# A change to a kernel

A Trainium2 kernel in raw Bass. Each change is traced through the code before it is run; then its result is given, and at the end why.

## The inputs

From the reference program:

~~~python
D_MODEL = 1024
BATCH = 1
SEQ = 256
DEPTH = 2
CHUNK = 64
EXPAND = 2
D_INNER = EXPAND * D_MODEL
POOL_WINDOWS = (2, 4, 8, 16)
N_POOL_GROUPS = len(POOL_WINDOWS)
POOL_GROUP = D_INNER // N_POOL_GROUPS
HGRN_HEAD_DIM = 128
HGRN_HEADS = D_INNER // HGRN_HEAD_DIM
N_MIXERS = 2
N_POOL_LAYERS = (DEPTH + 1) // 2
N_HGRN_LAYERS = DEPTH // 2
EPS = 1e-6
DEPTH_2 = 1
GRID_W = 64
CTX_LEN = 256
HEAD_DIM = 64
ATT_W = D_MODEL // 2
NA_HEADS = ATT_W // HEAD_DIM
NA_ROWS_MAX = 8
NA_COLS = 16
NA_QCOLS = 16
SG_W = D_MODEL // 4
SG_GROUPS = 4
SG_CHUNK = 128
CV_W = D_MODEL // 4
CV_GROUPS = 4
CV_KERNEL = 31
MIX_W = ATT_W + SG_W + CV_W
N_IN = 3 * ATT_W + 2 * SG_W + 2 * CV_W
D_FF = 256 * ((8 * D_MODEL // 3 + 255) // 256)
FFN_KERNEL = 3
NEG_INF = -1e30
_drawn_inputs = setup_inputs
def setup_inputs(seed=0):
    out = dict(first_inputs(seed))
    for name, value in second_inputs(seed + 1).items():
        if name != "x":
            out[name + "_2"] = value
    return out
def setup_inputs(seed=0):
    import zlib
    import numpy as np
    out = dict(_drawn_inputs(seed))
    spreads = {}
    factors = {'norm1_g_2': 5.311,
     'na_rpb_2': 8.0,
     'sg_norm_g_2': 8.0,
     'sg_norm_b_2': 24.314,
     'sg_b_2': 4.881,
     'cv_b_2': 64.0,
     'cv_norm_g_2': 57.764,
     'cv_norm_b_2': 180.524,
     'norm2_g_2': 3.556,
     'ffn_conv_b_2': 23.274}
    for name, (base, spread) in spreads.items():
        noise = np.random.default_rng([zlib.crc32(name.encode()), seed]).standard_normal(out[name].shape)
        drawn = base * np.exp(spread * noise) if base else spread * noise
        out[name] = __import__('jax').numpy.asarray(drawn.astype(out[name].dtype))
    for name, factor in factors.items():
        out[name] = (out[name] * factor).astype(out[name].dtype)
    return out
~~~

## The kernel

This version passes the check below. Parts that the changes do not touch are left out, as marked.

~~~python
from contextlib import ExitStack, contextmanager
import concourse.bass as bass
from concourse import mybir
P = 128
TOK = 256
D = 1024
KD = D // P
INNER = 2048
KI = INNER // P
HEADS = KI
ATT = 512
NA_HEADS = 8
DFF = 2816
KF = DFF // P
GRID = 64
TAPS = 31
SLAB = 4096
EPS = 1e-6
LEVELS = 8
F32 = mybir.dt.float32
F32R = mybir.dt.float32r
U8 = mybir.dt.uint8
I32 = mybir.dt.int32
ALU = mybir.AluOpType
ACT = mybir.ActivationFunctionType
AX_X = mybir.AxisListType.X
PE_, ACT_, DVE_, POOL_, SP_ = "PE", "ACT", "DVE", "POOL", "SP"
class Signal:
    def __init__(self, nc, stack, name):
        self.sem = stack.enter_context(nc.semaphore(name))
        self.count = 0
        self.offset = 0
        self.all = None
    def on(self, instruction, k=1):
        instruction.then_inc(self.sem, k)
        self.count += k
        return (self.sem, self.offset + self.count)
def build(nc, h, out):
    stack = ExitStack()
    with stack:
        _build(nc, h, out, stack)
def _build(nc, h, out, stack):
    pe, act, dve, pool, sp = nc.tensor, nc.scalar, nc.vector, nc.gpsimd, nc.sync
    stack.enter_context(nc.allow_non_contiguous_dma(reason="short rows of parameters"))
    base = (nc.sbuf_base + 63) // 64 * 64
    top = [base]
    def at(offset, name, shape, dt=F32):
        return nc.alloc_sbuf_tensor_at(name, [P] + shape, dt, offset=offset)
    def size(shape, dt):
        n = 1
        for x in shape:
            n *= x
        return (n * (1 if dt == U8 else 4) + 31) // 32 * 32
    def fixed(name, shape, dt=F32):
        t = at(top[0], name, shape, dt)
        top[0] += size(shape, dt)
        return t
    class Region:
        def __init__(self, nbytes):
            self.start, self.end = top[0], top[0] + nbytes
            top[0] = self.end
            assert self.end <= nc.sbuf_usable_end, (self.end, nc.sbuf_usable_end)
            self.next = self.start
        def restart(self, skip=0):
            self.next = self.start + skip
        def new(self, name, shape, dt=F32):
            t = at(self.next, name, shape, dt)
            self.next += size(shape, dt)
            assert self.next <= self.end, (name, self.next - self.end)
            return t
# ... lines 71 to 73 left out
    XT = fixed("XT", [KD, TOK])
    XH = fixed("XH", [KD, TOK], F32R)
    XL = fixed("XL", [KD, TOK], F32R)
# ... lines 77 to 79 left out
    sel8 = fixed("sel8", [15])
# ... lines 81 to 88 left out
    rstd = fixed("rstd", [2, TOK])
    eps = fixed("eps", [2])
    stats = fixed("stats", [2, 8])
    soft = fixed("soft", [2, 4])
    rM = Region(2 * KF * TOK * 4)
    rR = Region(nc.sbuf_usable_end - top[0])
    acc = [stack.enter_context(nc.psum_tensor(f"acc{b}", [P, 512], F32)) for b in range(4)]
    misc = [stack.enter_context(nc.psum_tensor(f"misc{b}", [P, 512], F32)) for b in range(4)]
    def sig(name):
        return Signal(nc, stack, name)
# ... lines 99 to 103 left out
    acc_free = [sig(f"acc_free{b}") for b in range(4)]
    V, A, G, T = (sig(n) for n in ("vector_step", "scalar_step", "pool_step", "tensor_step"))
    step_of = {V: dve, A: act, G: pool, T: pe}
    chains = (V, A, G, T)
    def wait(eng, *tokens):
        for t in tokens:
            if t is not None:
                eng.wait_ge(t[0], t[1])
    def v(f, *after, **k):
        wait(dve, *after)
        return V.on(f())
    def a(f, *after):
        wait(act, *after)
        return A.on(f())
    def g(f, *after):
        wait(pool, *after)
        return G.on(f())
    def latest(chain):
        return (chain.sem, chain.offset + chain.count)
    @contextmanager
    def loop(passes, **per):
        each = [per.get(n, 0) for n in "VAGT"]
        before = [c.count for c in chains]
        with nc.Fori(0, passes) as i:
            for c, n, k in zip(chains, each, before):
                c.offset, c.count = i * n + k, 0
            yield i
            got = [c.count for c in chains]
        for c, n, k in zip(chains, each, before):
            c.offset, c.count = 0, k + n * passes
        assert got == each, f"steps counted in a pass: {got}, stated: {each}"
    def earlier(token, steps):
        return (token[0], token[1] - steps)
    def view(t, offset, *dims):
        whole = t[:, :] if len(t.shape) == 2 else t[:, :, :]
        return bass.AP(whole.tensor, offset, [list(whole.ap[0])] + [list(d) for d in dims])
    def load(pair, j, src, first=False):
        if not first:
            for done in (lo_done, lo_pool):
                sp.wait_ge(done.sem, 2 * pair + j + 1)
        parts = src if isinstance(src, list) else [src]
        k, n = parts[0].shape[1], sum(part.shape[2] for part in parts)
        dst, c = raw[j][:, 0:k * n].rearrange("p (k n) -> p k n", k=k), 0
        for part in parts:
            wide = part.shape[2]
            sp.dma_start(dst[:, :, c:c + wide], part).then_inc(raw_in[j].sem, 64 * wide // n)
            c += wide
    def split(pair, j, tiles_before, width=SLAB):
        act.wait_ge(raw_in[j].sem, 64 * pair + 64)
        if tiles_before is not None:
            act.wait_ge(tile_done.sem, tiles_before)
        half, part = width // 2, width // 8 * 3
        for c in (slice(0, half), slice(half, width)):
            act.activation(w_hi[j][:, c], raw[j][:, c], ACT.Copy).then_inc(hi_done.sem, 1)
        for eng, halves_done, c, done in ((pool, 1, slice(0, part), lo_pool), (dve, 2, slice(part, width), lo_done)):
            eng.wait_ge(hi_done.sem, 4 * pair + 2 * j + halves_done)
            eng.tensor_tensor(w_lo[j][:, c], raw[j][:, c], w_hi[j][:, c].bitcast(F32),
                              ALU.subtract).then_inc(done.sem, 1)
    def weights(j, k, skip=0, n=None):
        n = SLAB // k if n is None else n
        return [w[j][:, 0:n * k].rearrange("p (k n) -> p k n", k=k) for w in (w_hi, w_lo)]
    def slab_ready(pair, j):
        for done in (lo_done, lo_pool):
            pe.wait_ge(done.sem, 2 * pair + j + 3)
    def project(q, b, w, cols, X, K, ready=None):
        pe.wait_ge(acc_free[b].sem, q + 1)
        (wh, wl), (xh, xl) = w, X
        o = acc[b][:, 0:TOK]
        for k in range(K):
            if ready:
                wait(pe, ready[k])
            pe.matmul(o, wh[:, k, cols:cols + P], xh[:, k, :], start=k == 0, stop=False)
            pe.matmul(o, wh[:, k, cols:cols + P], xl[:, k, :], start=False, stop=False)
            m = pe.matmul(o, wl[:, k, cols:cols + P], xh[:, k, :], start=False, stop=k == K - 1)
        m.then_inc(tile_done.sem, 1)
    def project_tokens(q, b, w, cols, width, X, K, half, at_col=0, first=True, last=True):
        if first:
            pe.wait_ge(acc_free[b].sem, q + 1)
        (wh, wl), (xh, xl) = w, X
        o = acc[b][:, at_col:at_col + width]
        ts = slice(half * P, half * P + P)
        for k in range(K):
            pe.matmul(o, xh[:, k, ts], wh[:, k, cols:cols + width], start=k == 0, stop=False)
            pe.matmul(o, xh[:, k, ts], wl[:, k, cols:cols + width], start=False, stop=False)
            m = pe.matmul(o, xl[:, k, ts], wh[:, k, cols:cols + width], start=False, stop=k == K - 1)
        if last:
            m.then_inc(tile_done.sem, 1)
    def complete(eng, q, b):
        eng.wait_ge(tile_done.sem, 4 * q + b + 1)
    def freed(q, b, instruction):
        instruction.then_inc(acc_free[b].sem, 1)
        return (acc_free[b].sem, q + 2)
    def rows(w, k):
        return w.rearrange("(k p) n -> p k n", k=k)
# ... lines 198 to 201 left out
    w_hgrn_out = rows(h["hgrn_w_out"][0], KI)
# ... lines 203 to 206 left out
    w_ada = rows(h["ada_w_2"][0], KD)
    def pool_in(grp, gate):
        return w_pool_in[:, :, bass.ds(grp * 512 + gate * INNER, 512)]
    def pool_grp(grp):
        return w_grp[bass.ds(grp, 1)].rearrange("a (k p) n -> p (a k) n", k=4)
    def out_slab(w, n):
        return w[:, :, bass.ds(n * 256, 256)]
    def head_slab(i, j):
        n = 2 * i + j
        both = (3 - j) * INNER + i * 2 * P
        return [w_hgrn_in[:, :, bass.ds(c, wide)] for c, wide in
                ((n * P, P), (n * P + INNER, P), (both, 2 * P))]
    def up_slab(n):
        return [w_up[:, :, bass.ds(n * 256 + m * DFF, 256)] for m in range(2)]
    def down_slab(n):
        return w_down[:, :, bass.ds(n * P, P)]
# ... lines 223 to 233 left out
    SQ = rM.new("SQ", [KD, TOK])
# ... lines 235 to 253 left out
    def param(name, i=0, n=1):
        t, r, k = place[name]
        if isinstance(i, int):
            return table[t][:, r + i:r + i + n]
        return table[t][:, bass.ds(i + r, n)]
# ... lines 259 to 266 left out
    sel_ok = v(lambda: dve.memset(sel8[:, 7:8], 1.0))
# ... lines 268 to 273 left out
    for l in range(7):
        B = 1 << l
# ... lines 276 to 283 left out
    for n in range(4):
        w = 2 << n
        for half, (c0, c1) in enumerate(((0, 256), (256, 384))):
# ... lines 287 to 289 left out
            b3 = g(lambda: pool.affine_select(out=bb, in_=bb, compare_op=ALU.is_ge, fill=0.0, base=w - 1,
                                              pattern=[[-1, c1 - c0]], channel_multiplier=1), b2)
    def roots(X, sq, ready, bank, *free):
        for k in range(KD):
            t = ready[k]
            if X is not None:
                t = a(lambda: act.activation(sq[:, k, :], X[:, k, :], ACT.Square, bias=0.0), t)
            wait(pe, t, *(free if k == 0 else ()))
            m = pe.matmul(misc[bank][:, 0:TOK], ones[:, :], sq[:, k, :], start=k == 0, stop=k == KD - 1)
        t = T.on(m)
        a(lambda: act.activation(eps[:, 1:2], eps[:, 0:1], ACT.Sqrt, bias=0.0), eps_ok)
        t = a(lambda: act.activation(rstd[:, 1, :], misc[bank][:, 0:TOK], ACT.Sqrt, bias=eps[:, 0:1], scale=1.0 / D), t)
        return v(lambda: dve.reciprocal(rstd[:, 0, :], rstd[:, 1, :]), t)
    def normed(X, xn, gain_of, ready):
        return [v(lambda: dve.scalar_tensor_tensor(out=xn[:, k, :], in0=X[:, k, :], scalar=gain_of(k),
                                                   in1=rstd[:, 0, :], op0=ALU.mult, op1=ALU.mult), ready)
                for k in range(KD)]
    def norm_in(X, xn, hi, lo, gain_of, shift_of, ready):
        rounded, done = [], []
        for k in range(KD + 2):
# ... lines 310 to 321 left out
    def turn_in(src, dst, arrived, frees):
        wait(pe, arrived, *frees)
        done = []
        for n, (half, kq) in enumerate(((0, 0), (1, 0), (0, 4), (1, 4))):
            for k in range(4):
                m = pe.transpose(misc[n][:, k * P:k * P + P],
                                 src[:, half, (kq + k) * P:(kq + k + 1) * P], ident[:, :])
            t = T.on(m)
            done.append(v(lambda: dve.tensor_copy(
                dst[:, kq:kq + 4, half * P:half * P + P],
                misc[n][:, :].rearrange("p (k t) -> p k t", k=4)), t))
        return [done[1 + 2 * (k // 4)] for k in range(KD)]
# ... lines 334 to 362 left out
    MH = rM.new("MH", [KF, TOK], F32R)
    ML = rM.new("ML", [KF, TOK], F32R)
    def ada_load(eng, chunk, n, *after):
        wait(eng, *after)
        eng.dma_start(ada_raw[n][:, :, :], w_ada[:, 4 * n:4 * n + 4, bass.ds(chunk * 512, 512)])\
            .then_inc(s_ada[n].sem, 16)
    def ada(turn, accs, free):
        read, summed = [], {}
# ... lines 371 to 384 left out
    def ada_sum(accs, *after):
        wait(pe, *after)
        for m in accs:
            for n in range(4):
                ins = pe.matmul(misc[1][:, 4 * m + n:4 * m + n + 1], ada_acc[:, m, n * P:n * P + P],
                                ones[:, 0:1], start=True, stop=True)
        return T.on(ins)
    def ada_store(m, chunk, summed):
        tb, r, _ = place["ada_b_2"]
        d, bias = (mod, mod_ctx, mod)[m][:, bass.ds(chunk * 4, 4)], table[tb][:, bass.ds(chunk * 4 + r, 4)]
        return v(lambda: dve.tensor_tensor(d, misc[1][:, 4 * m:4 * m + 4], bias, ALU.add), summed)
    W8 = [weights(j, 8) for j in range(2)]
    W4 = [weights(j, 4, n=512) for j in range(2)]
    W16 = [weights(j, 16) for j in range(2)]
    W22 = [weights(j, KF, n=P) for j in range(2)]
    X = (XH, XL)
    split(0, 0, None)
    split(0, 1, None)
    r0 = param("hgrn_lower_bounds", 0, KI)
    r1 = param("hgrn_lower_bounds", KI, KI)
    t = v(lambda: dve.tensor_tensor(lb[:, 2, :], r0, r1, ALU.max), par_ok)
    v(lambda: dve.tensor_tensor(lb[:, 0, :], r0, lb[:, 2, :], ALU.subtract), t)
    t = v(lambda: dve.tensor_tensor(lb[:, 1, :], r1, lb[:, 2, :], ALU.subtract))
    t = a(lambda: act.activation(lb[:, 0:2, :], lb[:, 0:2, :], ACT.Exp, bias=0.0), t)
    t = v(lambda: dve.tensor_tensor(lb[:, 2, :], lb[:, 0, :], lb[:, 1, :], ALU.add), t)
    t = v(lambda: dve.reciprocal(lb[:, 2, :], lb[:, 2, :]), t)
    v(lambda: dve.tensor_tensor(lb[:, 3, :], lb[:, 0, :], lb[:, 2, :], ALU.mult), t)
    t = v(lambda: dve.tensor_tensor(lb[:, 1, :], lb[:, 1, :], lb[:, 2, :], ALU.mult), t)
    t = v(lambda: dve.tensor_tensor(lb[:, 0, :], lb[:, 3, :], lb[:, 1, :], ALU.add), t)
    t = v(lambda: dve.tensor_tensor(lb[:, 0, :], lb[:, 0, :], lb[:, 3, :], ALU.subtract), t)
    lb_ok = v(lambda: dve.tensor_scalar(lb[:, 1, :], lb[:, 0, :], -1.0, 1.0, ALU.mult, ALU.add), t)
    silu_ok = a(lambda: act.activation(silu_c[:, :], param("c_2", 0, 16), ACT.Silu, bias=0.0), par_ok)
    wait(pe, xn_ok[-1], band_ok)
    wait(dve, silu_ok)
    v(lambda: dve.memset(ada_acc[:, 2, :], 0.0))
    def pool_group(i, e):
        grp, q, turn = 2 * i + e, 6 * i + 3 * e, 4 * i + 2 * e
        for n, src in enumerate((pool_in(grp, 0), pool_in(grp, 1), pool_grp(grp))):
            u = 3 * e + n
            if n == 2:
                for b in range(2):
                    ada_load(sp, grp, b, (V.sem, latest(V)[1] - 4 * (1 - b)))
            load(3 * i + u // 2, u % 2, src)
        step = [(3 * i + (3 * e + n) // 2, (e + n) % 2) for n in range(3)]
        ahead = [(3 * i + (3 * e + n + 2) // 2, (e + n) % 2) for n in range(3)]
        slab_ready(*step[0])
        for b in range(4):
            project_tokens(q, b, W8[step[0][1]], (b // 2) * 256, 256, X, KD, b % 2)
        read = ada(turn, (0, 1), latest(T))
        wait(act, latest(T))
        for b in range(4):
            complete(act, q, b)
            f = (b // 2) * 256
            freed(q, b, act.activation(v_tok[:, b % 2, f:f + 256], acc[b][:, 0:256], ACT.Copy))
        split(*ahead[0], 4 * q + 4, 4 * 512)
        slab_ready(*step[1])
        pools = []
        for b in range(4):
            project(q + 1, b, W8[step[1][1]], b * P, X, KD)
            for f in ((0, 1), (2, 3), (), ())[b]:
                wait(pe, *((acc_free[n].sem, q + 2) for n in (2 * (f // 2), 2 * (f // 2) + 1)))
                o = misc[2 + f // 2][:, (f % 2) * TOK:(f % 2) * TOK + TOK]
                pe.matmul(o, v_tok[:, 0, f * P:f * P + P], band[:, bass.ds(grp, 1), 0:TOK],
                          start=True, stop=False)
                m = pe.matmul(o[:, P:TOK], v_tok[:, 1, f * P:f * P + P], band[:, bass.ds(grp, 1), TOK:384],
                              start=False, stop=True)
                if f % 2:
                    pools.append(T.on(m))
        summed = ada_sum((0, 1, 2), read[1])
        for n in range(2):
            pt = misc[2 + n][:, :].rearrange("p (k t) -> p k t", k=2)
            t = a(lambda: act.activation(p_hi[:, 2 * n:2 * n + 2, :], pt, ACT.Copy), pools[n])
            ada_load(act, 4 + grp, n, read[n])
            p_ok = v(lambda: dve.tensor_tensor(p_lo[:, 2 * n:2 * n + 2, :], pt,
                                               p_hi[:, 2 * n:2 * n + 2, :].bitcast(F32), ALU.subtract), t)
        wait(act, p_ok)
        for b in range(4):
            complete(act, q + 1, b)
            freed(q + 1, b, act.activation(sg[:, b, :], acc[b][:, 0:TOK], ACT.Silu, bias=0.0))
        ada_store(2, 3 + grp, summed)
        ada_store(0, grp, summed)
        ada_store(1, grp, summed)
        split(*ahead[1], 4 * q + 8)
        slab_ready(*step[2])
        wait(pe, p_ok)
        for b in range(4):
            project(q + 2, b, W4[step[2][1]], b * P, (p_hi, p_lo), 4)
        rounded = []
        for b in range(5):
            if b < 4:
                wait(dve, (acc_free[b].sem, q + 3))
                complete(dve, q + 2, b)
                t = freed(q + 2, b, dve.scalar_tensor_tensor(
                    out=sg[:, b, :], in0=acc[b][:, 0:TOK], scalar=param("pool_scale", 4 * grp + b, 1),
                    in1=sg[:, b, :], op0=ALU.mult, op1=ALU.mult))
                rounded.append(a(lambda: act.activation(MH[:, bass.ds(4 * grp + b, 1), :], sg[:, b, :], ACT.Copy), t))
            if b > 0:
                n = bass.ds(4 * grp + b - 1, 1)
                m_ok = v(lambda: dve.tensor_tensor(ML[:, n, :], sg[:, b - 1, :], MH[:, n, :].bitcast(F32),
                                                   ALU.subtract), rounded[b - 1])
        split(*ahead[2], 4 * q + 12)
        ada(turn + 1, (2,), summed)
    with loop(2, V=66, A=12, T=6) as i:
        pool_group(i, 0)
        pool_group(i, 1)
    m_ok = (V.sem, latest(V)[1] - 8)
    pair, q = 6, 12
    def out_projection(pair, q, w, sq, between=None, **per):
        first = latest(A)[1]
        with loop(2, **per) as i:
            for j in range(2):
                load(pair + i, j, out_slab(w, 2 * i + j))
                if between:
                    between.first(2 * i + j)
                slab_ready(pair + i, j)
                for n in range(2):
                    b = 2 * j + n
                    project(q + i, b, W16[j], n * P, (MH, ML), KI)
                    complete(dve, q + i, b)
                    x = XT[:, bass.ds(4 * i + b, 1), :]
                    t = freed(q + i, b, dve.tensor_tensor(x, acc[b][:, 0:TOK], x, ALU.add))
                    a(lambda: act.activation(sq[:, bass.ds(4 * i + b, 1), :], x, ACT.Square, bias=0.0), t)
                split(pair + i + 1, j, 4 * (q + i) + 2 * j + 2)
                if between:
                    between.last(2 * i + j)
        return [(A.sem, first + 1 + k) for k in range(KD)]
    wait(pe, m_ok)
    class LateAda:
        def first(n):
            for b in range(2):
                ada_load(act, 8 + n, b, (V.sem, latest(V)[1] - 4 * (1 - b)))
        def last(n):
            t = ada_store(2, 7 + n, ada_sum((2,), latest(V)))
            ada(8 + n, (2,), t)
    SQ2 = at(p_hi_at, "SQ2", [KD, TOK])
    squares = out_projection(pair, q, w_pool_out, SQ2, between=LateAda, V=18, A=4, T=2)
    last_chunk = latest(V)
    pair, q = pair + 2, q + 2
    t = roots(None, SQ2, squares, 0)
    xn_ok = norm_in(XT, SQ2, XH, XL, lambda k: param("norm_g", KD + k), None, t)[-1]
    ada_store(2, 11, ada_sum((2,), last_chunk))
    wait(pe, xn_ok)
    rM.restart()
    KQ = rM.new("KQ", [LEVELS * 2, TOK])
    QK = [rM.new(f"QK{j}", [2, TOK]) for j in range(2)]
    DD = [rM.new(f"DD{j}", [2, TOK]) for j in range(2)]
    AT = [rM.new(f"AT{j}", [3, P]) for j in range(2)]
    VT = rM.new("VT", [2, 2 * P])
    sigma = rM.new("sigma", [2, TOK])
    gsig = rM.new("gsig", [2, TOK])
    rR.restart()
    O = rR.new("O", [HEADS + 2, TOK])
    SG = rR.new("SG", [HEADS, TOK])
    zs = squares[-1]
    for t0 in (KQ, *QK, *AT, VT):
        zs = g(lambda: pool.memset(t0[:, :, :], 0.0), zs)
    wait(pe, zs)
    wait(act, zs)
    wait(dve, zs)
    def score_matmuls(j):
        kk, qq = QK[j][:, 0, :], QK[j][:, 1, :]
        for n in range(2):
            pe.matmul(misc[0][:, n * P:n * P + P], kk[:, n * P:n * P + P], qq[:, n * P:n * P + P],
                      start=True, stop=True)
        col = 2 * P
        for l in range(7):
            B = 1 << l
            for n in range(2):
                bank, c = divmod(col, 512)
                lhs = kk[:, n * P:n * P + P] if l == 0 else KQ[:, 2 * l, n * P:n * P + P]
                rhs = view(KQ, (2 * l + 1) * TOK + n * P + B, (2 * B, 64 // B), (1, B))
                o = misc[bank][:, c:c + 64].rearrange("p (n b) -> p n b", b=B)
                pe.matmul(o, lhs, rhs, start=True, stop=True)
                col += 64
        bank, c = divmod(col, 512)
        return T.on(pe.matmul(misc[bank][:, c:c + P], KQ[:, 14, 0:P], KQ[:, 15, P:TOK], start=True, stop=True))
    def score_copies(j):
        md = view(mask_diag, 0, (0, 2), (1, P))
        t = v(lambda: dve.copy_predicated(AT[j][:, 0:3:2, :], md, misc[0][:, 0:2 * P].rearrange("p (n t) -> p n t", n=2)))
        col = 2 * P
        for l in range(7):
            B = 1 << l
            bank, c = divmod(col, 512)
            dims = [(2 * B, 64 // B), (1, B)]
            o = view(AT[j], B, (2 * P, 2), *dims)
            m = view(mask_level, l * 64, (0, 2), (B, 64 // B), (1, B))
            d = misc[bank][:, c:c + P].rearrange("p (n m b) -> p n m b", n=2, b=B)
            dve.drain()
            t = v(lambda: dve.copy_predicated(o, m, d))
            col += P
        bank, c = divmod(col, 512)
        return v(lambda: dve.tensor_copy(AT[j][:, 1, :], misc[bank][:, c:c + P]), t)
    def value_matmuls(j):
        o = misc[3][:, 0:TOK]
        c = slice(j * P, j * P + P)
        pe.matmul(o, VT[:, 0, c], AT[j][:, 0:2, :], start=True, stop=False)
        return T.on(pe.matmul(o[:, P:TOK], VT[:, 1, c], AT[j][:, 2, :], start=False, stop=True))
    def levels(j, ready):
        for l in range(LEVELS):
            B = 1 << l
            dims = [(2 * B, P // B), (TOK + B, 2), (1, B)]
            src, dec, o = view(QK[j], 0, *dims), view(DD[j], 0, *dims), view(KQ, l * 2 * TOK, *dims)
            made = v(lambda: dve.tensor_tensor(o, src, dec, ALU.mult), ready)
            if l < LEVELS - 1:
                other = view(DD[j], TOK + 2 * B - 1, (2 * B, P // B), (-B, 2), (0, B))
                ready = v(lambda: dve.tensor_tensor(dec, dec, other, ALU.mult))
        return made
    def head(i, j, q0, pair0):
        n, q, pair = 2 * i + j, q0 + 2 * i + j, pair0 + i
        load(pair, j, head_slab(i, j))
        before_v, before_a = latest(V), latest(A)
        o = view(ones, 0, (0, 2), (1, P))
        suffix = g(lambda: pool.tensor_tensor(DD[j][:, 0, :].rearrange("p (a t) -> p a t", a=2), o, o, ALU.mult),
                   before_v)
        slab_ready(pair, j)
        project(q, 0, W8[j], 0, X, KD)
        project(q, 1, W8[j], P, X, KD)
        wait(pe, before_v, before_a)
        if j == 0:
            wait(pe, *((acc_free[b].sem, q + 1) for b in (2, 3)))
        scored = score_matmuls(1 - j)
        o_done = value_matmuls(j)
        for b in (2, 3):
            if j == 0:
                project(q, b, W8[0], b * P, X, KD)
            else:
                project_tokens(q, b, W8[1], 2 * P, 2 * P, X, KD, b - 2)
        complete(act, q, 0)
        freed(q, 0, act.activation(QK[j][:, 1, :], acc[0][:, 0:TOK], ACT.Copy))
        complete(act, q, 1)
        wait(act, before_a)
        act.activation(sigma[:, 0, :], acc[1][:, 0:TOK], ACT.Sigmoid, bias=0.0, scale=-1.0)
        sig_ok = freed(q, 1, act.activation(sigma[:, 1, :], acc[1][:, 0:TOK], ACT.Sigmoid, bias=0.0))
        l0, l1 = lb[:, 0, bass.ds(n, 1)], lb[:, 1, bass.ds(n, 1)]
        wait(act, sig_ok)
        a(lambda: act.activation(QK[j][:, 0, :], sigma[:, 0, :], ACT.Copy, scale=l1))
        factors = a(lambda: act.activation(DD[j][:, 1, :], sigma[:, 1, :], ACT.Identity, bias=l0, scale=l1))
        a(lambda: act.activation(O[:, bass.ds(n, 1), :], misc[3][:, 0:TOK], ACT.Copy), o_done)
        g_ok = []
        for b in (2, 3):
            complete(act, q, b)
            if j == 0:
                g_ok.append(a(lambda: act.activation(gsig[:, b - 2, :], acc[b][:, 0:TOK], ACT.Sigmoid, bias=0.0)))
            else:
                freed(q, b, act.activation(VT[:, b - 2, :], acc[b][:, 0:TOK], ACT.Copy))
        wait(dve, factors, suffix, scored)
        levels(j, None)
        dve.drain()
        score_copies(1 - j)
        for b, ready in zip((2, 3), g_ok):
            wait(dve, ready)
            freed(q, b, dve.scalar_tensor_tensor(out=SG[:, bass.ds(n + b - 2, 1), :], in0=acc[b][:, 0:TOK],
                                                 scalar=param("hgrn_norm_g", n + b - 2, 1),
                                                 in1=gsig[:, b - 2, :], op0=ALU.mult, op1=ALU.mult))
        split(pair + 1, j, 4 * q + 4)
    VH = 2 * LEVELS - 1 + 9
    with loop(HEADS // 2, V=2 * VH, A=8, G=2, T=4) as i:
        head(i, 0, q, pair)
        head(i, 1, q, pair)
    pair, q = pair + HEADS // 2, q + HEADS
    wait(pe, latest(V), latest(A), *((acc_free[b].sem, q + 1) for b in (2, 3)))
    t = value_matmuls(0)
    scored = score_matmuls(1)
    a(lambda: act.activation(O[:, HEADS, :], misc[3][:, 0:TOK], ACT.Copy), t)
    wait(dve, scored)
    t = score_copies(1)
    wait(pe, t, latest(A))
    t = value_matmuls(1)
    o_ok = a(lambda: act.activation(O[:, HEADS + 1, :], misc[3][:, 0:TOK], ACT.Copy), t)
    rM.restart()
    OSQ = rM.new("OSQ", [HEADS, TOK])
    L8 = at(rM.start + KI * TOK * 4, "L8", [8, P])
    R8 = at(rM.start + (KF + KI) * TOK * 4, "R8", [2, 512])
    t = g(lambda: pool.memset(L8[0:8, :, :], 0.0), o_ok)
    sel_rows = g(lambda: pool.affine_select(out=L8[0:8, :, :], in_=L8[0:8, :, :], compare_op=ALU.not_equal,
                                            fill=1.0, base=0, pattern=[[-1, 8], [0, P]], channel_multiplier=1), t)
    wait(act, o_ok)
    for c in range(2):
        t = a(lambda: act.activation(OSQ[:, 8 * c:8 * c + 8, :], O[:, 2 + 8 * c:10 + 8 * c, :], ACT.Square, bias=0.0))
        wait(pe, t, sel_ok)
        for n in range(8):
            m = pe.matmul(misc[0][0:8, c * TOK:c * TOK + TOK], sel8[:, 7 - n:15 - n], OSQ[:, 8 * c + n, :],
                          start=n == 0, stop=n == 7)
        t = T.on(m)
    t = v(lambda: dve.tensor_scalar(R8[0:8, 0, :], misc[0][0:8, :], 1.0 / P, EPS, ALU.mult, ALU.add), t)
    t = a(lambda: act.activation(R8[0:8, 1, :], R8[0:8, 0, :], ACT.Sqrt, bias=0.0), t)
    root = v(lambda: dve.reciprocal(R8[0:8, 0, :], R8[0:8, 1, :]), t)
    rM.restart()
    MH = rM.new("MH_b", [KF, TOK], F32R)
    ML = rM.new("ML_b", [KF, TOK], F32R)
    wait(pe, root, sel_rows)
    wait(act, root)
    read = {0: root, 1: root}
    for n in range(0, HEADS, 2):
        b = (n // 2) % 2
        bank = misc[1 + b]
        wait(pe, read[b])
        for k in range(2):
            m = pe.matmul(bank[:, k * TOK:k * TOK + TOK], L8[0:8, (n + k) % 8, :],
                          R8[0:8, 0, (n // 8) * TOK:(n // 8) * TOK + TOK], start=True, stop=True)
        t = T.on(m)
        both = slice(n + 2, n + 4)
        pv = bank[:, :].rearrange("p (k t) -> p k t", k=2)
        read[b] = t = v(lambda: dve.tensor_tensor(O[:, both, :], O[:, both, :], pv, ALU.mult), t)
        t = v(lambda: dve.tensor_tensor(O[:, both, :], O[:, both, :], SG[:, n:n + 2, :], ALU.mult), t)
        t = a(lambda: act.activation(MH[:, n:n + 2, :], O[:, both, :], ACT.Copy), t)
        m_ok = v(lambda: dve.tensor_tensor(ML[:, n:n + 2, :], O[:, both, :], MH[:, n:n + 2, :].bitcast(F32),
                                           ALU.subtract), t)
    wait(pe, m_ok)
    SQ3 = at(rR.start + 16384, "SQ3", [KD, TOK])
    squares = out_projection(pair, q, w_hgrn_out, SQ3, A=4)
    pair, q = pair + 2, q + 2
    rM.restart()
    MIXH = rM.new("MIXH", [8, TOK], F32R)
    MIXL = rM.new("MIXL", [8, TOK], F32R)
    HCH = rM.new("HCH", [KD, TOK], F32R)
    HCL = rM.new("HCL", [KD, TOK], F32R)
    QT = rM.new("QT", [4, TOK])
    CP = rM.new("CP", [2, TOK + TAPS - 1])
    CA = rM.new("CA", [2, TOK])
    U = rM.new("U", [2, TOK])
    rR.restart()
    BIAS = rR.new("BIAS", [2, NA_HEADS, TOK])
    KT = rR.new("KT", [4, 2 * TOK])
    VV = rR.new("VV", [4, ATT])
    VG = rR.new("VG", [2, TOK])
    SR = rR.new("SR", [2, TOK])
    BS = rM.new("BS", [2, P])
    WS = rstd[:, :, :].rearrange("p a (b q) -> p (a b) q", b=2)
    c_tok = at(rM.start, "c_tok", [2, D])
    XC = at(rM.start + 8192, "XC", [KD, TOK])
    ws_in = at(rM.start + 32768, "ws_in", [4, P])
    pad = at(rM.start + 36864, "pad", [P])
    REL = 31
    rpb = at(rM.start + 36864 + 512, "rpb", [REL])
    scratch = nc.dram_tensor("rpb_padded", (NA_HEADS * 15, P), F32, kind="Internal").ap()
    def cols2(n, width=512):
        return w_in2[:, :, n:n + width]
    load(pair, 0, cols2(2048))
    load(pair, 1, cols2(1536))
    for b in range(4):
        for eng in (sp, pool, act, dve, pe):
            eng.wait_ge(acc_free[b].sem, q + 1)
    sp.dma_start(c_tok[:, :, :], h["ctx_2"][0].rearrange("(a p) n -> p a n", a=2)).then_inc(s_ctx.sem, 16)
    def whole(name):
        return h[name].ap if False else h[name]
    def spread(name, offset, n, parts):
        return bass.AP(h[name].tensor, offset, [[0, parts], [1, n]])
    n_rows = 0
    for k, name in enumerate(("sg_norm_g_2", "sg_norm_b_2")):
        sp.dma_start(SR[:, k, :], spread(name, 0, 256, P)).then_inc(s_row.sem, 16)
        n_rows += 16
    for n in range(4):
# ... lines 738 to 742 left out
    sp.dma_start(rpb[0:120, :], h["na_rpb_2"].rearrange("a h r c -> (a h r) c")).then_inc(s_pad.sem, 16)
    t = g(lambda: pool.memset(pad[:, :], 0.0))
    back = view(rpb, REL - 1, (-1, REL))
    t = g(lambda: pool.tensor_copy(pad[0:120, 48:48 + REL], bass.AP(back.tensor, REL - 1, [[back.ap[0][0], 120], [-1, REL]])),
          t, (s_pad.sem, 16))
    wait(sp, t)
# ... lines 749 to 751 left out
    for r in range(4):
        for r2 in range(4):
# ... lines 754 to 756 left out
            n_bias += 16
    pool.wait_ge(s_bias.sem, n_bias)
    for a0 in range(2):
        for r in range(2):
            part = BIAS[64 * r:64 * r + 64, a0, :, :].rearrange("p h (r c) -> p (h r) c", c=GRID)
            left, right = part[:, :, 16:64], part[:, :, 0:48]
            t = g(lambda: pool.affine_select(out=left, in_=left, compare_op=ALU.is_ge, fill=-1e30, base=55,
                                             pattern=[[0, 32], [-1, 48]], channel_multiplier=-1))
            bias_ok = g(lambda: pool.affine_select(out=right, in_=right, compare_op=ALU.is_ge, fill=-1e30,
                                                   base=-56, pattern=[[0, 32], [1, 48]],
                                                   channel_multiplier=1), t)
    wait(pool, bias_ok)
    for n, (gname, m0, s0) in enumerate((("norm1_g_2", mod, 8), ("norm1_g_2", mod_ctx, 8), ("norm2_g_2", mod, 32))):
        gain_ok = v(lambda: dve.scalar_tensor_tensor(out=gain[:, n, :], in0=m0[:, s0:s0 + 8], scalar=1.0,
                                                     in1=param(gname, 0, 8), op0=ALU.add, op1=ALU.mult))
    t = roots(None, SQ3, squares, 0)
    x_ok = normed(XT, XT, lambda k: param("final_g", k), t)
    t = roots(XT, SQ3, x_ok, 0, x_ok[0])
    wait(dve, gain_ok)
    xn_ok = norm_in(XT, SQ3, XH, XL, lambda k: gain[:, 0, k:k + 1], lambda k: mod[:, k:k + 1], t)
    HC = (HCH, HCL)
    for n, (c, j) in enumerate(((512, 0), (1024, 1), (0, 0))):
        load(pair + 1 + n // 2, j, cols2(c))
    load(pair + 2, 1, w_out2[:, :, 0:512])
    load(pair + 3, 0, w_out2[:, :, 512:1024])
    load(pair + 3, 1, up_slab(0))
    slab_ready(pair, 0)
    for b in range(4):
        project(q, b, W8[0], b * P, X, KD, xn_ok if b == 0 else None)
    cz = v(lambda: dve.memset(CP[:, :, :], 0.0), (s_scr.sem, 16))
    for f in range(2):
        complete(act, q, 2 + f)
        t = freed(q, 2 + f, act.activation(CA[:, f, :], acc[2 + f][:, 0:TOK], ACT.Sigmoid, bias=0.0))
        wait(dve, t, cz)
        complete(dve, q, f)
        gated = freed(q, f, dve.tensor_tensor(CP[:, f, 15:15 + TOK], acc[f][:, 0:TOK], CA[:, f, :], ALU.mult))
    split(pair + 1, 0, 4 * q + 4)
    q += 1
    chain = [gated, gated]
    xc_ok = turn_in(c_tok, XC, (s_ctx.sem, 16), ())
    def conv(k0, k1):
        for k in range(k0, k1):
            for f in range(2):
                w, x = param("cv_w_2", 2 * k + f), CP[:, f, k:k + TOK]
                if k == 0:
                    chain[f] = v(lambda: dve.tensor_scalar(CA[:, f, :], x, w, param("cv_b_2", f), ALU.mult,
                                                           ALU.add), (acc_free[f].sem, q + 1), chain[f])
                else:
                    chain[f] = v(lambda: dve.scalar_tensor_tensor(out=CA[:, f, :], in0=x, scalar=w, in1=CA[:, f, :],
                                                                  op0=ALU.mult, op1=ALU.add), chain[f])
    def context():
        t = roots(XC, SQ3, xc_ok, 0, xc_ok[-1])
        return norm_in(XC, SQ3, HCH, HCL, lambda k: gain[:, 1, k:k + 1], lambda k: mod_ctx[:, k:k + 1], t)[-1]
    slab_ready(pair, 1)
    for b in range(2):
        project(q, b, W8[1], b * P, X, KD)
    for b in range(2):
        project_tokens(q, 2 + b, W8[1], 256, 256, X, KD, b)
    for b in range(2):
        complete(act, q, b)
        u_ok = freed(q, b, act.activation(U[:, b, :], acc[b][:, 0:TOK], ACT.Gelu_apprx_tanh, bias=0.0))
    split(pair + 1, 1, 4 * q + 4)
    hc_ok = context()
    pe.wait_ge(s_row.sem, n_rows)
    dve.wait_ge(s_row.sem, n_rows)
    wait(pe, hc_ok)
    for n in range(4):
        m = pe.transpose(misc[3][:, n * P:n * P + P], ws_in[:, n, :], ident[:, :])
    t = T.on(m)
    ws_ok = v(lambda: dve.tensor_copy(WS, misc[3][:, :].rearrange("p (g q) -> p g q", g=4)), t)
    conv(0, 8)
    for b in range(2):
        complete(act, q, 2 + b)
        t = freed(q, 2 + b, act.activation(VG[:, b, :], acc[2 + b][:, 0:TOK], ACT.Gelu_apprx_tanh, bias=0.0))
        t = v(lambda: dve.bn_stats(stats[:, b, 0:6], VG[:, b, :]), t)
        t = v(lambda: dve.bn_aggr(stats[:, b, 6:8], stats[:, b, 0:6]), t)
        t = v(lambda: dve.tensor_scalar(stats[:, b, 0:1], stats[:, b, 7:8], EPS, None, ALU.add), t)
        t = a(lambda: act.activation(stats[:, b, 1:2], stats[:, b, 0:1], ACT.Sqrt, bias=0.0), t)
        t = v(lambda: dve.reciprocal(stats[:, b, 2:3], stats[:, b, 1:2]), t)
        t = v(lambda: dve.tensor_scalar(VG[:, b, :], VG[:, b, :], stats[:, b, 6:7], stats[:, b, 2:3], ALU.subtract,
                                        ALU.mult), t)
        t = v(lambda: dve.tensor_tensor(VG[:, b, :], VG[:, b, :], SR[:, 0, :], ALU.mult), t)
        vg_ok = v(lambda: dve.tensor_tensor(VG[:, b, :], VG[:, b, :], SR[:, 1, :], ALU.add), t)
    q += 1
    slab_ready(pair + 1, 0)
    for who, xx in enumerate((X, HC)):
        if who:
            wait(pe, hc_ok)
        for b in range(4):
            project(q + who, b, W8[0], b * P, xx, KD)
            complete(act, q + who, b)
            k_ok = freed(q + who, b, act.activation(KT[:, b, who * TOK:who * TOK + TOK], acc[b][:, 0:TOK], ACT.Copy))
        if who == 0:
            wait(pe, vg_ok, ws_ok)
            for n in range(4):
                for half in range(2):
                    c = (n // 2) * TOK + half * P
                    m = pe.matmul(misc[0][64 * (n % 2):64 * (n % 2) + 64, c:c + P],
                                  VG[:, half, n * 64:n * 64 + 64], WS[:, n, :], start=True, stop=True)
            mixed = T.on(m)
    split(pair + 2, 0, 4 * q + 8)
    q += 2
    conv(8, 20)
    wait(dve, mixed, u_ok)
    mv = misc[0][:, :].rearrange("p (f a t) -> p f a t", f=2, a=2)
    uv = U[:, :, :].rearrange("p f (a t) -> p f a t", a=2)
    bsv = view(BS, 0, (P, 2), (0, 2), (1, P))
    t = v(lambda: dve.tensor_tensor(mv, mv, bsv, ALU.add))
    t = v(lambda: dve.tensor_tensor(uv, uv, mv, ALU.mult), t)
    t = a(lambda: act.activation(MIXH[:, 4:6, :], U[:, :, :], ACT.Copy), t)
    v(lambda: dve.tensor_tensor(MIXL[:, 4:6, :], U[:, :, :], MIXH[:, 4:6, :].bitcast(F32), ALU.subtract), t)
    slab_ready(pair + 1, 1)
    for b in range(4):
        project_tokens(q, b, W8[1], 0, 512, (X, HC)[b // 2], KD, b % 2)
        complete(act, q, b)
        v_ok = freed(q, b, act.activation(VV[:, b, :], acc[b][:, :], ACT.Copy))
    split(pair + 2, 1, 4 * q + 4)
    q += 1
    conv(20, TAPS)
    slab_ready(pair + 2, 0)
    for b in range(4):
        project(q, b, W8[0], b * P, X, KD)
        complete(act, q, b)
        q_ok = freed(q, b, act.activation(QT[:, b, :], acc[b][:, 0:TOK], ACT.Copy))
    split(pair + 3, 0, 4 * q + 4)
    q += 1
    caf = CA[:, :, :].rearrange("p f t -> p (f t)")
    rsf = rstd[:, :, :].rearrange("p f t -> p (f t)")
    def group_sum(src, *after):
        wait(pe, *after)
        return T.on(pe.matmul(acc[3][:, :], block64[:, :], src, start=True, stop=True))
    def group_norm():
        t = group_sum(caf, chain[0], chain[1], (acc_free[3].sem, q + 1))
        yield
        t = v(lambda: dve.scalar_tensor_tensor(out=caf, in0=acc[3][:, :], scalar=-1.0 / 64, in1=caf, op0=ALU.mult,
                                               op1=ALU.add), t)
        t = a(lambda: act.activation(rsf, caf, ACT.Square, bias=0.0), t)
        yield
        t = group_sum(rsf, t)
        yield
        t = a(lambda: act.activation(rsf, acc[3][:, :], ACT.Sqrt, bias=eps[:, 0:1], scale=1.0 / 64), t)
        t = v(lambda: dve.reciprocal(rsf, rsf), t)
        t = v(lambda: dve.tensor_tensor(caf, caf, rsf, ALU.mult), t)
        yield
        for f in range(2):
            t2 = v(lambda: dve.tensor_scalar(CA[:, f, :], CA[:, f, :], param("cv_norm_g_2", f),
                                             param("cv_norm_b_2", f), ALU.mult, ALU.add), t)
        t = a(lambda: act.activation(CA[:, :, :], CA[:, :, :], ACT.Silu, bias=0.0), t2)
        t = a(lambda: act.activation(MIXH[:, 6:8, :], CA[:, :, :], ACT.Copy), t)
        yield
        v(lambda: dve.tensor_tensor(MIXL[:, 6:8, :], CA[:, :, :], MIXH[:, 6:8, :].bitcast(F32), ALU.subtract), t)
    SS = [at(rM.start + 16384 + 2048 * n, f"SS{n}", [512]) for n in range(2)]
    EE = [at(rM.start + 20480 + 2048 * n, f"EE{n}", [512]) for n in range(2)]
    PT = [at(rM.start + 24576 + 4096 * n, f"PT{n}", [4, TOK]) for n in range(2)]
    wait(pe, q_ok, k_ok, v_ok)
    wait(dve, bias_ok, v_ok)
    scale = 0.125
    s_read, e_read = [None, None], [None, None]
    s_tok, p_tok, turned, pv_done = {}, {}, {}, {}
    def scores(n, half):
        r0 = 64 * (n % 2)
        wait(pe, s_read[half])
        s_tok[n, half] = T.on(pe.matmul(misc[half][:, :], QT[r0:r0 + 64, n // 2, half * P:half * P + P],
                                        KT[r0:r0 + 64, n // 2, :], start=True, stop=True))
    def view4(t, offset):
        whole = t[:, :, :, :]
        return bass.AP(whole.tensor, offset, [list(whole.ap[0]), [-1, TOK]])
    def softmax(n, half):
        S, E = SS[half], EE[half]
        t = v(lambda: dve.scalar_tensor_tensor(out=S[:, 0:TOK], in0=misc[half][:, 0:TOK], scalar=scale,
                                               in1=view4(BIAS, (half * NA_HEADS + n) * TOK + TOK - 1), op0=ALU.mult, op1=ALU.add), s_tok[n, half])
        t = s_read[half] = v(lambda: dve.tensor_scalar(S[:, TOK:512], misc[half][:, TOK:512], scale, None, ALU.mult))
        t = v(lambda: dve.tensor_reduce(soft[:, half, 0:1], S[:, :], AX_X, ALU.max, negate=True), t)
        wait(act, e_read[half])
        t = a(lambda: act.activation(E[:, :], S[:, :], ACT.Exp, bias=soft[:, half, 0:1],
                                     accum_out=soft[:, half, 1:2]), t)
        t = v(lambda: dve.reciprocal(soft[:, half, 2:3], soft[:, half, 1:2]), t)
        p_tok[n, half] = v(lambda: dve.tensor_scalar(E[:, :], E[:, :], soft[:, half, 2:3], None, ALU.mult), t)
    def turn(n, half):
        wait(pe, p_tok[n, half])
        if n > 0:
            wait(pe, turned[n - 1, half])
        for k in range(4):
            m = pe.transpose(misc[2 + half][:, k * P:k * P + P], EE[half][:, k * P:k * P + P], ident[:, :])
        e_read[half] = t = T.on(m)
        turned[n, half] = a(lambda: act.activation(
            PT[n % 2][:, :, half * P:half * P + P], misc[2 + half][:, :].rearrange("p (k t) -> p k t", k=4), ACT.Copy),
            t, pv_done.get(n - 2))
    def values(n):
        r0, b = 64 * (n % 2), n // 2
        wait(pe, turned[n, 0], turned[n, 1])
        if n % 2 == 0:
            pe.wait_ge(acc_free[b].sem, q + 1)
        for k in range(4):
            m = pe.matmul(acc[b][r0:r0 + 64, 0:TOK], VV[:, k, n * 64:n * 64 + 64], PT[n % 2][:, k, :],
                          start=k == 0, stop=k == 3)
        if n % 2 == 0:
            return T.on(m)
        m.then_inc(tile_done.sem, 1)
        return (tile_done.sem, 4 * q + b + 1)
    def finish(n):
        pv_done[n] = values(n)
        if n % 2:
            b = n // 2
            complete(act, q, b)
            t = a(lambda: act.activation(MIXH[:, b, :], acc[b][:, 0:TOK], ACT.Copy))
            wait(dve, t)
            return freed(q, b, dve.tensor_tensor(MIXL[:, b, :], acc[b][:, 0:TOK],
                                                 MIXH[:, b, :].bitcast(F32), ALU.subtract))
# ... lines 966 to 980 left out
    x_ok, squares = [], []
# ... lines 982 to 1001 left out
    GP = at(rR.start + 16384, "GP", [2, TOK + 2])
    GC = at(rR.start + 20480, "GC", [2, TOK])
    rM.restart()
    MH = rM.new("MH_c", [KF, TOK], F32R)
    ML = rM.new("ML_c", [KF, TOK], F32R)
# ... lines 1007 to 1009 left out
    wait(act, gz)
    def up(pr, j, n, q, ready=None):
        slab_ready(pr, j)
        before_v, before_a = latest(V), latest(A)
# ... lines 1014 to 1032 left out
        gated = []
# ... lines 1034 to 1041 left out
        both = bass.ds(2 * n, 2)
# ... lines 1043 to 1045 left out
    pair, q = pair + 4, q + 1
# ... lines 1047 to 1054 left out
    pair, q = pair + 5, q + 10
    tiles = 4 * q
    def down(i, j, ahead):
        n = 2 * i + j
        load(pair + i, j, down_slab(n))
        slab_ready(pair + i, j)
        pe.wait_ge(acc_free[j].sem, q + i + 1)
        (wh, wl) = W22[j]
        o = acc[j][:, 0:TOK]
# ... lines 1064 to 1082 left out
    OT = at(rR.start + 24576, "OT", [2, D])
# ... lines 1084 to 1097 left out
_INS = ["x", "norm_g", "pool_w_in", "pool_w_grp", "pool_scale", "pool_w_out", "hgrn_w_in",
# ... lines 1099 to 1103 left out
def kernel(**inputs):
# ... lines 1105 to 1109 left out
    for name in _INS:
        a = _np.ascontiguousarray(inputs[name])
        arrays[f"in_{name}_dram"] = a
        args[name] = nc.dram_tensor(f"in_{name}_dram", a.shape, mybir.dt.from_np(a.dtype),
                                    kind="ExternalInput").ap()
    out = nc.dram_tensor("out_0_dram", (1, TOK, D), F32, kind="ExternalOutput").ap()
# ... lines 1116 to 1119 left out
~~~

## The check

Each version is built for the chip and then run in the instruction-level simulator with its race detector on. The run must end, and the outputs must be finite and agree with the reference within bounds. A version can fail by a data race, a semaphore race, a deadlock, NaN or inf, wrong values, a read of memory that it has not written, or a refusal by the build. The simulator fills memory that was never written with NaN and refuses most reads of bytes that still belong to an earlier tile.

## Change 1, to the kernel above

~~~diff
--- before.py
+++ after.py
@@ -489,7 +489,7 @@
         pool_group(i, 1)
     m_ok = (V.sem, latest(V)[1] - 8)
     pair, q = 6, 12
-    def out_projection(pair, q, w, sq, between=None, **per):
+    def out_projection(pair, q, w, sq, between=None, ready=None, **per):
         first = latest(A)[1]
         with loop(2, **per) as i:
             for j in range(2):
@@ -499,7 +499,7 @@
                 slab_ready(pair + i, j)
                 for n in range(2):
                     b = 2 * j + n
-                    project(q + i, b, W16[j], n * P, (MH, ML), KI)
+                    project(q + i, b, W16[j], n * P, (MH, ML), KI, ready if b == 0 else None)
                     complete(dve, q + i, b)
                     x = XT[:, bass.ds(4 * i + b, 1), :]
                     t = freed(q + i, b, dve.tensor_tensor(x, acc[b][:, 0:TOK], x, ALU.add))
@@ -642,57 +642,68 @@
         head(i, 0, q, pair)
         head(i, 1, q, pair)
     pair, q = pair + HEADS // 2, q + HEADS
+    OSQ = [at(rM.start + 36864, "OSQ0", [8, TOK]), at(rM.start + 8192, "OSQ1", [8, TOK])]
+    L8 = at(rM.start + 16384, "L8", [8, P])
+    def head_squares(c, heads):
+        return {n: a(lambda: act.activation(OSQ[c][:, n, :], O[:, 2 + 8 * c + n, :], ACT.Square, bias=0.0))
+                for n in heads}
+    def head_sums(c, squared):
+        wait(pe, (acc_free[c].sem, q + 1))
+        for n in range(8):
+            wait(pe, squared[n])
+            m = pe.matmul(acc[c][0:8, 0:TOK], sel8[:, 7 - n:15 - n], OSQ[c][:, n, :], start=n == 0, stop=n == 7)
+        return T.on(m)
+    def head_roots(c, t):
+        t = a(lambda: act.activation(rstd[0:8, c, :], acc[c][0:8, 0:TOK], ACT.Sqrt, bias=eps[0:8, 0:1],
+                                     scale=1.0 / P), t)
+        return v(lambda: dve.reciprocal(rstd[0:8, c, :], rstd[0:8, c, :]), t)
     wait(pe, latest(V), latest(A), *((acc_free[b].sem, q + 1) for b in (2, 3)))
     t = value_matmuls(0)
     scored = score_matmuls(1)
-    a(lambda: act.activation(O[:, HEADS, :], misc[3][:, 0:TOK], ACT.Copy), t)
+    o_read = a(lambda: act.activation(O[:, HEADS, :], misc[3][:, 0:TOK], ACT.Copy), t)
+    wait(act, o_read)
+    squared = head_squares(0, range(8))
+    summed = head_sums(0, squared)
+    t = g(lambda: pool.memset(L8[0:8, :, :], 0.0), scored)
+    sel_rows = g(lambda: pool.affine_select(out=L8[0:8, :, :], in_=L8[0:8, :, :], compare_op=ALU.not_equal,
+                                            fill=1.0, base=0, pattern=[[-1, 8], [0, P]], channel_multiplier=1), t)
     wait(dve, scored)
     t = score_copies(1)
-    wait(pe, t, latest(A))
+    wait(pe, t, o_read)
     t = value_matmuls(1)
+    wait(act, scored)
+    squared = head_squares(1, range(7))
+    root = [head_roots(0, summed)]
     o_ok = a(lambda: act.activation(O[:, HEADS + 1, :], misc[3][:, 0:TOK], ACT.Copy), t)
-    rM.restart()
-    OSQ = rM.new("OSQ", [HEADS, TOK])
-    L8 = at(rM.start + KI * TOK * 4, "L8", [8, P])
-    R8 = at(rM.start + (KF + KI) * TOK * 4, "R8", [2, 512])
-    t = g(lambda: pool.memset(L8[0:8, :, :], 0.0), o_ok)
-    sel_rows = g(lambda: pool.affine_select(out=L8[0:8, :, :], in_=L8[0:8, :, :], compare_op=ALU.not_equal,
-                                            fill=1.0, base=0, pattern=[[-1, 8], [0, P]], channel_multiplier=1), t)
     wait(act, o_ok)
-    for c in range(2):
-        t = a(lambda: act.activation(OSQ[:, 8 * c:8 * c + 8, :], O[:, 2 + 8 * c:10 + 8 * c, :], ACT.Square, bias=0.0))
-        wait(pe, t, sel_ok)
-        for n in range(8):
-            m = pe.matmul(misc[0][0:8, c * TOK:c * TOK + TOK], sel8[:, 7 - n:15 - n], OSQ[:, 8 * c + n, :],
-                          start=n == 0, stop=n == 7)
-        t = T.on(m)
-    t = v(lambda: dve.tensor_scalar(R8[0:8, 0, :], misc[0][0:8, :], 1.0 / P, EPS, ALU.mult, ALU.add), t)
-    t = a(lambda: act.activation(R8[0:8, 1, :], R8[0:8, 0, :], ACT.Sqrt, bias=0.0), t)
-    root = v(lambda: dve.reciprocal(R8[0:8, 0, :], R8[0:8, 1, :]), t)
+    squared |= head_squares(1, (7,))
+    root.append(head_roots(1, head_sums(1, squared)))
     rM.restart()
     MH = rM.new("MH_b", [KF, TOK], F32R)
     ML = rM.new("ML_b", [KF, TOK], F32R)
-    wait(pe, root, sel_rows)
-    wait(act, root)
-    read = {0: root, 1: root}
-    for n in range(0, HEADS, 2):
-        b = (n // 2) % 2
-        bank = misc[1 + b]
-        wait(pe, read[b])
-        for k in range(2):
-            m = pe.matmul(bank[:, k * TOK:k * TOK + TOK], L8[0:8, (n + k) % 8, :],
-                          R8[0:8, 0, (n // 8) * TOK:(n // 8) * TOK + TOK], start=True, stop=True)
-        t = T.on(m)
-        both = slice(n + 2, n + 4)
-        pv = bank[:, :].rearrange("p (k t) -> p k t", k=2)
-        read[b] = t = v(lambda: dve.tensor_tensor(O[:, both, :], O[:, both, :], pv, ALU.mult), t)
-        t = v(lambda: dve.tensor_tensor(O[:, both, :], O[:, both, :], SG[:, n:n + 2, :], ALU.mult), t)
-        t = a(lambda: act.activation(MH[:, n:n + 2, :], O[:, both, :], ACT.Copy), t)
-        m_ok = v(lambda: dve.tensor_tensor(ML[:, n:n + 2, :], O[:, both, :], MH[:, n:n + 2, :].bitcast(F32),
-                                           ALU.subtract), t)
-    wait(pe, m_ok)
-    SQ3 = at(rR.start + 16384, "SQ3", [KD, TOK])
-    squares = out_projection(pair, q, w_hgrn_out, SQ3, A=4)
+    wait(pe, sel_rows)
+    wait(dve, o_ok)
+    read, rounded, m_ok = {}, {}, []
+    for n in range(0, HEADS + 2, 2):
+        if n < HEADS:
+            b = (n // 2) % 2
+            bank = misc[1 + b]
+            wait(pe, root[n // 8], read.get(b))
+            for k in range(2):
+                m = pe.matmul(bank[:, k * TOK:k * TOK + TOK], L8[0:8, (n + k) % 8, :],
+                              rstd[0:8, n // 8, :], start=True, stop=True)
+            t = T.on(m)
+            both = slice(n + 2, n + 4)
+            t2 = v(lambda: dve.tensor_tensor(SG[:, n:n + 2, :], SG[:, n:n + 2, :], O[:, both, :], ALU.mult))
+            pv = bank[:, :].rearrange("p (k t) -> p k t", k=2)
+            read[b] = t = v(lambda: dve.tensor_tensor(SG[:, n:n + 2, :], SG[:, n:n + 2, :], pv, ALU.mult), t, t2)
+            rounded[n] = a(lambda: act.activation(MH[:, n:n + 2, :], SG[:, n:n + 2, :], ACT.Copy), t)
+        if n > 0:
+            e = slice(n - 2, n)
+            m_ok += [v(lambda: dve.tensor_tensor(ML[:, e, :], SG[:, e, :], MH[:, e, :].bitcast(F32),
+                                                 ALU.subtract), rounded[n - 2])] * 2
+    SQ3 = at(rR.start, "SQ3", [KD, TOK])
+    squares = out_projection(pair, q, w_hgrn_out, SQ3, ready=m_ok, A=4)
     pair, q = pair + 2, q + 2
     rM.restart()
     MIXH = rM.new("MIXH", [8, TOK], F32R)
~~~

### Trace

1. Hunks in order.
 - `out_projection` takes `ready`, passed to `project` only when `b == 0`.
 - The norm tail after the HGRN loop is rebuilt. `OSQ` becomes two tiles (rM+36864 and rM+8192), and `L8` stays at rM+16384. Sums go to `acc[0]`/`acc[1]` instead of `misc[0]`, and roots go to `rstd` instead of `R8`.
 - `sel_ok`, `wait(pe, root, sel_rows)`, `wait(act, root)` and `wait(pe, m_ok)` go. `o_read`, per-head tokens, further waits on `scored` and a list `m_ok` come in.
 - Products accumulate into `SG` instead of `O`, and the ML subtraction lags one trip.
 - `SQ3` moves from rR+16384 to rR+0.

2. `ready`: `m_ok` gains two entries at each of n = 2, 4, ..., 16, which is 8 × 2 = 16 = KI. `project` reads `ready[k]` for k = 0..15. The tokens are fixed pairs, so both passes of the loop wait on values already bound to come. The stated A=4 is unchanged, since the added waits are not counted steps. The index range fits.

3. rM layout of the head loop in bytes: KQ 0–16384, QK0 16384–18432, QK1 –20480, DD0 –22528, DD1 –24576, AT0 –26112, AT1 –27648, VT –29696, sigma –31744, gsig –33792. The region is 2·22·256·4 = 45056. `OSQ0` fills 36864–45056, exactly to the end, over nothing live.

4. Does `L8` (16384–20480) overwrite QK1 while it is used? Its memset waits `scored`, the T token of `score_matmuls(1)`. PE had waited `latest(V), latest(A)` before that, so `levels(1)` on DVE and the ACT writes are covered too. QK0 was last read by head 1's `score_matmuls(0)`, an earlier T step, and the Trainium skill's tensor-engine page says matmuls complete in program order. Ordered.

5. `OSQ1` covers KQ levels 4–7 (8192–16384). ACT runs `wait(act, scored)` before `head_squares(1, range(7))`. That call reads O slots 10..16. Slot 16 is O[HEADS], written by `o_read`, which ACT has waited for. Slot 17 is squared only after `wait(act, o_ok)`. Every square has its writer first.

6. Removed `sel_ok`: it is an early V token, and PE waits `latest(V)` before `head_sums(0)`, which is a larger count on the same semaphore. `eps[0:8, 0:1]` was already read on ACT behind `eps_ok` in `roots`.

7. PSUM: `head_sums(c)` waits `acc_free[c]` at q+1, so the heads' readers of banks 0 and 1 are finished. ACT reads `acc[c][0:8]`, then DVE takes the reciprocal. The next writer of `acc[0]` is `project(q, 0)`. Its `acc_free` wait passes at once, but its first matmul waits `ready[0]`, which lies behind `rounded[0]`, `root[0]` and that ACT read. `acc[1]` is written after all 16 `ready` waits, hence behind `root[1]`. No bank conflict.

8. `rstd`: ACT writes [0:8, 0, :] after `wait(act, scored)`, which lies behind the V steps that read the old rstd in the previous norm. PE waits `root[n // 8]` before reading. Both operands of that matmul sit on partitions 0–7. `misc[1]`/`misc[2]` are first rewritten after `root[0]`, a V step later than `score_copies(1)`.

9. Product loop. n = 0: `read.get(0)` is None, SG[0:2] is multiplied by O[2:4], then by bank 1. n = 2: bank 2, then ML[0:2] behind `rounded[0]`. n = 8: root[1] is used; MH[8:10] lands on OSQ1, whose PE reads precede root[1]. n = 16: only ML[14:16]. Those bytes, 22528+14336 = 36864 onward, lie on OSQ0, read long before. MH heads 0–15 end at 16384, so L8 survives. ML over DD1, AT and VT follows `wait(dve, o_ok)`. This holds.

10. `SQ3` at rR+0..8192 now covers O[0..7]. The first Square into it waits for a freed tile whose matmuls waited all of `m_ok`, behind every DVE read of O. Good against O.

11. What else uses rR+0..8192 while SQ3 lives? After out_projection comes `rR.restart()`, then `BIAS = rR.new("BIAS", [2, NA_HEADS, TOK])`, of 2·8·256·4 = 16384 bytes at rR+0. KT follows at rR+16384, 8192 bytes. The old SQ3 lay exactly on KT, which is first written after `context()`. The new SQ3 lies exactly on the a0 = 0 half of BIAS.

12. Are the two uses ordered? The Pool loop writes `BIAS[64*r:64*r+64, a0, :, :]` with `affine_select` in place, after `pool.wait_ge(s_bias.sem, n_bias)`. PE, in `roots(None, SQ3, squares, 0)`, reads `sq[:, k, :]` waiting only on the `squares` tokens. Then ACT writes SQ3 with Square in `roots(XT, SQ3, ...)`, waiting on x_ok (V). The common waits of SP and Pool are `acc_free[b]` at q+1, which precede the final Squares and all of roots. `bias_ok` is awaited only by Pool itself and by DVE just before attention. So neither direction is ordered: Pool against PE reads, and Pool against ACT writes. The DMA fill lines are left out, but the printed Pool writes suffice.

13. Beyond the race, `context()` also passes SQ3 to `roots` and `norm_in`, so the biases for a0 = 0 would be lost before `softmax` reads them through `view4(BIAS, ...)`. That is wrong values, but met later.

14. Weighing: the rebuilt norm tail holds on every traced access. The moved SQ3 collides with BIAS on every schedule, with no semaphore between Pool's accesses and those of PE and ACT. The race detector should meet this before any output comparison, so a data race is forecast, with wrong attention biases behind it.

Verdict before the run: it fails with a data race (chance of passing: 3 in 100).

### Result

The version failed with a data race.

~~~text
RaceCondition: Single-core race (core 0)
WRITE(BIAS_4026) without proper synchronization with prior op READ(SQ3_3590) which is PE instruction #3757, but this WRITE is only synchronized with PE instructions through #3756. The current op is SDMA packets on HWDGE queue of SP (qSPDynamicHW) engines 0,1,2,3,4,5,6,7,8,9,10,11,12,13,14,15 (#106 on engine 0).
Prior Instruction I-4129 :  PE Matmult wait:S[scalar_step]>=155 out=[dt.float32@misc0_set:[[512, 128], [1, 256]]] in=[dt.float32@SQ3_3590_set:[[2048, 128], [1, 256]], dt.float32@ones_59_set:[[128, 128], [1, 128]]] start_tensor_calc=True stop_tensor_calc=False tile_size=(128, 128) tile_position=(0, 0) 
Current Instruction I-4079 :  SP DMACopy wait:S[scratch_out]>=16 out=[dt.float32@BIAS_4026_set+192:[[4096, 64], [256, 8], [1, 64]]] in=[dt.float32@rpb_padded_set+896:[[1, 64], [1920, 8], [1, 64]]] queue=qSPDynamicHW mode=Copy oob_is_err=True cce_op=AluOpType.bypass single_packet=False ant_dge_precooked=False  update:S[bias_in]+=16
~~~

## Trying a fix

Step 12 found it: SP's I-4079 fills `BIAS_4026` after only `scratch_out>=16`, knowing PE through #3756, while PE #3757 (I-4129, awaiting `scalar_step>=155`) reads `SQ3_3590`. The new `SQ3` offset causes it. The repair needs bytes outside `BIAS`; rR+16384 is its exact end.

~~~diff
--- before.py
+++ after.py
@@ -703,5 +703,5 @@
             m_ok += [v(lambda: dve.tensor_tensor(ML[:, e, :], SG[:, e, :], MH[:, e, :].bitcast(F32),
                                                  ALU.subtract), rounded[n - 2])] * 2
-    SQ3 = at(rR.start, "SQ3", [KD, TOK])
+    SQ3 = at(rR.start + 16384, "SQ3", [KD, TOK])
     squares = out_projection(pair, q, w_hgrn_out, SQ3, ready=m_ok, A=4)
     pair, q = pair + 2, q + 2
~~~

`SQ3` then fills rR+16384 to 24576: clear of `BIAS`, and on `KT`, first written after `context()`. It now covers O[16..17] and SG[0..5], which the new tail uses. The first Square follows a tile whose matmuls waited all sixteen `m_ok` entries, so DVE's last reads of both come first. No count or space total moves. The remaining risk is a fault in the rebuilt tail that the race hid. Chance of passing: 93 in 100.

The patched version passed the check.

The run confirms that moving `SQ3` back to rR+16384 removes the race and that the rebuilt norm tail passes with it; the patched version was not run on a chip. This cures the fault, since the two buffers no longer share bytes. It gives up the new address alone. Ordering the fill and Pool's edits of `BIAS` after `context()`'s last use of `SQ3` is another way, not tried here. A wait put in front of the fill where it stands would deadlock: SP issues the fill before `load(pair + 1, 0)`, and ACT waits for that load in `split(pair + 1, 0, 4 * q + 4)` before it reaches `context()`. The fill would have to move behind the loads that ACT waits for before `context()`.

## Why change 1 failed

The rule is that when different engines, or an engine and another engine's DMA, use two tiles over the same bytes, semaphore waits, direct or through other engines, must order one's last use before the other's first write. It comes from the message, and the Trainium skill's overview calls unsynchronised concurrent access to one memory a real hazard. Before the change, `wait(pe, hc_ok)`, the K projections and `complete(act, q + who, b)` kept `SQ3`'s last use ahead of the copy into KT. Part of `norm_in` is left out, so that `hc_ok` covers its last use of `SQ3` rests on the passing runs. A chip could give wrong values: an early DMA changes the sum of squares, a late Square overwrites the bias (not run).

The trace in hindsight. The forecast was right. Steps 11 and 12 decided it, with `acc_free[b]` at q+1 too early to order the two uses. The message names SP's DMA, where step 12 argued from Pool's `affine_select` because the fill lines are left out; the cause is the same. Step 13's "would be lost" was not run. The recounts hold: 16 entries in `m_ok`, OSQ0 ending at 45056, ML[14] at 36864. The pass of the patched version also supports steps 2 to 9 in the simulator, as it keeps the whole rebuilt tail.

To carry over. When a buffer placed by a raw offset moves, list every earlier and later tile on its new bytes, including those made after a `restart()` and DMA targets. Then find, for each, what orders the last use of the earlier of the two before the first write of the later: across engines, and between an engine and another engine's DMA, a semaphore wait or a chain of them.
